# A change to a kernel

A Trainium2 kernel in Tile. Each change is traced through the code before it is run; then its result is given, and at the end why.

## The inputs

From the reference program:

~~~python
D_MODEL = 2048
BATCH = 1
SEQ = 1024
DEPTH = 1
MEM_LEN = 256
EPS = 1e-6
Q_BLOCK = 128
NEG_BIG = 1e9
MLA_HEADS = 8
MLA_NOPE = 128
MLA_ROPE = 64
MLA_V = 128
MLA_Q_RANK = 512
MLA_KV_RANK = 512
ROPE_THETA = 10000.0
NSA_HEADS = 4
NSA_DK = 192
NSA_DV = 128
CMP_LEN = 32
CMP_STRIDE = 16
SLC_LEN = 64
SLC_TOPN = 16
WIN = 512
MEM_HEADS = 4
MEM_DH = 128
MLA_WIDTH = MLA_HEADS * MLA_V
NSA_WIDTH = NSA_HEADS * NSA_DV
MEM_WIDTH = MEM_HEADS * MEM_DH
MIX_WIDTH = MLA_WIDTH + NSA_WIDTH + MEM_WIDTH
IN_SPLITS = (
    MLA_Q_RANK, MLA_KV_RANK, MLA_ROPE, MLA_WIDTH,
    NSA_HEADS * NSA_DK, NSA_DK, NSA_DV, NSA_DK, NSA_DV,
    NSA_DK, NSA_DV, 3 * NSA_HEADS, NSA_WIDTH,
    MEM_WIDTH, MEM_WIDTH,
)
D_IN = sum(IN_SPLITS)
kernel_name = "hybrid_mla_nsa_memory_block"
_drawn_inputs = setup_inputs
def setup_inputs(seed: int = 0) -> dict:
    key = jax.random.key(seed)
    ks = jax.random.split(key, 20)
    def nrm(k, shape, scale):
        return jax.random.normal(k, shape, jnp.float32) * scale
    def gain(k, shape):
        return 1.0 + 0.01 * jax.random.normal(k, shape, jnp.float32)
    return {
        "x": nrm(ks[0], (BATCH, SEQ, D_MODEL), 1.0),
        "mem": nrm(ks[1], (BATCH, MEM_LEN, D_MODEL), 1.0),
        "norm_g": gain(ks[2], (DEPTH, D_MODEL)),
        "w_in": nrm(ks[3], (DEPTH, D_MODEL, D_IN), D_MODEL ** -0.5),
        "q_norm_g": gain(ks[4], (DEPTH, MLA_Q_RANK)),
        "w_uq": nrm(ks[5], (DEPTH, MLA_Q_RANK, MLA_HEADS * (MLA_NOPE + MLA_ROPE)), MLA_Q_RANK ** -0.5),
        "kv_norm_g": gain(ks[6], (DEPTH, MLA_KV_RANK)),
        "w_ukv": nrm(ks[7], (DEPTH, MLA_KV_RANK, MLA_HEADS * (MLA_NOPE + MLA_V)), MLA_KV_RANK ** -0.5),
        "cmp_pe_k": nrm(ks[8], (DEPTH, CMP_LEN, NSA_DK), 0.02),
        "cmp_pe_v": nrm(ks[9], (DEPTH, CMP_LEN, NSA_DV), 0.02),
        "cmp_w1k": nrm(ks[10], (DEPTH, CMP_LEN * NSA_DK, NSA_DK), (CMP_LEN * NSA_DK) ** -0.5),
        "cmp_w2k": nrm(ks[11], (DEPTH, NSA_DK, NSA_DK), NSA_DK ** -0.5),
        "cmp_w1v": nrm(ks[12], (DEPTH, CMP_LEN * NSA_DV, NSA_DV), (CMP_LEN * NSA_DV) ** -0.5),
        "cmp_w2v": nrm(ks[13], (DEPTH, NSA_DV, NSA_DV), NSA_DV ** -0.5),
        "mem_norm_g": gain(ks[14], (DEPTH, D_MODEL)),
        "w_mem_kv": nrm(ks[15], (DEPTH, D_MODEL, 2 * MEM_WIDTH), D_MODEL ** -0.5),
        "w_out": nrm(ks[16], (DEPTH, MIX_WIDTH, D_MODEL), MIX_WIDTH ** -0.5),
        "final_norm_g": gain(ks[17], (D_MODEL,)),
    }
def setup_inputs(seed=0):
    import zlib
    import numpy as np
    out = dict(_drawn_inputs(seed))
    spreads = {}
    factors = {'norm_g': 8.0,
     'q_norm_g': 8.0,
     'kv_norm_g': 8.0,
     'cmp_pe_k': 8.0,
     'cmp_pe_v': 64.0,
     'cmp_w1k': 4.211,
     'cmp_w2k': 4.26,
     'mem_norm_g': 8.0,
     'final_norm_g': 31.896}
    for name, (base, spread) in spreads.items():
        noise = np.random.default_rng([zlib.crc32(name.encode()), seed]).standard_normal(out[name].shape)
        drawn = base * np.exp(spread * noise) if base else spread * noise
        out[name] = __import__('jax').numpy.asarray(drawn.astype(out[name].dtype))
    for name, factor in factors.items():
        out[name] = (out[name] * factor).astype(out[name].dtype)
    return out
~~~

## The kernel

This version passes the check below. Parts that the changes do not touch are left out, as marked.

~~~python
from contextlib import ExitStack
import concourse.bass as bass
from concourse import mybir
from concourse._compat import with_exitstack
F32 = mybir.dt.float32
F32R = mybir.dt.float32r
AF = mybir.ActivationFunctionType
ALU = mybir.AluOpType
AX = mybir.AxisListType
P = 128
SEQ = 1024
DM = 2048
KT = DM // P
NQ = SEQ // P
EPS = 1e-6
BIG = 1e30
QS_MLA = 192.0 ** -0.5
QS_NSA = 192.0 ** -0.5
QS_MEM = 128.0 ** -0.5
SLOPES = [2.0 ** (-2.0 * (h + 1)) for h in range(4)]
KW = 1088
T_CQ = 0
T_CKV = 4
T_KCR = 8
T_KC = 9
T_VC = 10
T_KS = 11
T_KW = 12
T_KSW = 13
T_QM = 14
T_QN = 18
T_QNR = 22
T_ZMLA = 24
T_ZNSA = 32
T_ZMEM = 36
N_TILES = 40
def chunks(w):
    if w <= 512:
        return [(0, w, max(w, 256))]
    f = 384 if w == 640 else 512
    return [(0, f, f), (f, w - f, w - f)]
@with_exitstack
def hybrid_block_kernel(ctx: ExitStack, tc, a, out):
    nc = tc.nc
    V, S, G, PE = nc.vector, nc.scalar, nc.gpsimd, nc.tensor
    cst = ctx.enter_context(tc.tile_pool(name="cst", bufs=1))
    sb = ctx.enter_context(tc.tile_pool(name="sb", bufs=1))
    ps = ctx.enter_context(tc.tile_pool(name="ps", bufs=1, space=bass.MemoryType.PSUM))
    dr = ctx.enter_context(tc.tile_pool(name="dr", bufs=1, space=bass.MemoryType.DRAM))
    uid = [0]
    def nm(s):
        uid[0] += 1
        return f"{s}_{uid[0]}"
    def big(dt=F32R):
        return sb.tile([P, 2048], dt, tag="big", bufs=16, name=nm("big"))
    def whl():
        return (sb.tile([P, KW], F32R, tag="wh", bufs=4, name=nm("wh"))[:, :1024],
                sb.tile([P, KW], F32R, tag="wl", bufs=4, name=nm("wl"))[:, :1024])
    def wraw():
        return sb.tile([P, 1024], F32, tag="wraw", bufs=2, name=nm("wraw"))
    def work(dt=F32):
        return sb.tile([P, 1024], dt, tag="work", bufs=4, name=nm("work"))
    def rs(dt=F32R):
        return sb.tile([P, 1024], dt, tag="rs", bufs=2, name=nm("rs"))
    def small():
        return sb.tile([P, 32], F32, tag="st", bufs=10, name=nm("st"))
    def psS():
        return ps.tile([P, 512], F32, tag="S", bufs=4, name=nm("S"))
    def psT():
        return ps.tile([P, 512], F32, tag="T", bufs=2, name=nm("T"))
    def psO():
        return ps.tile([P, 512], F32, tag="O", bufs=1, name=nm("O"))
    def psJ():
        return ps.tile([P, 512], F32, tag="J", bufs=1, name=nm("J"))
    def load(dst, src):
        nc.sync.dma_start(dst, src)
    def store(dst, src):
        nc.sync.dma_start(dst, src)
    def f(ap):
        return ap.bitcast(F32)
    def lo_of(dst, src, hi, scale=None):
        if scale is None:
            V.tensor_tensor(dst, src, f(hi), op=ALU.subtract)
        else:
            V.scalar_tensor_tensor(dst, src, scale, f(hi), op0=ALU.mult, op1=ALU.subtract)
    def split(hi, lo, src, scale=None):
        if scale is None:
            S.activation(hi, src, AF.Copy)
        else:
            S.activation(hi, src, AF.Copy, scale=scale)
        lo_of(lo, src, hi, scale)
    def mm3(dst, sh, sl, mh, ml, start, stop):
        PE.matmul(dst, sh, mh, start=start, stop=False)
        PE.matmul(dst, sh, ml, start=False, stop=False)
        PE.matmul(dst, sl, mh, start=False, stop=stop)
    def rsqrt(dst, v, s, dim):
        V.tensor_scalar(v, v, 1.0 / dim, EPS, op0=ALU.mult, op1=ALU.add)
        S.activation(s, v, AF.Sqrt)
        V.reciprocal(dst, s)
        V.tensor_tensor(s, v, dst, op=ALU.mult)
        V.tensor_tensor(s, s, dst, op=ALU.mult)
        V.tensor_scalar(s, s, -0.5, 1.5, op0=ALU.mult, op1=ALU.add)
        V.tensor_tensor(dst, dst, s, op=ALU.mult)
    def const(name, shape, dt=F32):
        t = cst.tile(shape, dt, tag=name, name=name)
        load(t, a[name])
        return t
    ng = const("ng", [P, KT])
    def dram(name, shape):
        return dr.tile(shape, F32, name=name)
# ... lines 111 to 117 left out
    qrh = [dram(f"qrh{g}", [P, SEQ]) for g in range(2)]
    qrl = [dram(f"qrl{g}", [P, SEQ]) for g in range(2)]
    ksd = dram("ks", [P, 2048])
    kwd = dram("kw", [P, 2048])
    kswh = dram("kswh", [P, SEQ])
    kswl = dram("kswl", [P, SEQ])
    vsd = dram("vs", [P, 2048])
    vwd = dram("vw", [P, 2048])
    kcd = dram("kc", [P, 256])
    kmd = dram("km", [P, 2048])
    vmd = dram("vm", [P, 2048])
    posd = dram("pos", [64, KW])
    alid = [dram(f"ali{h}", [64, SEQ]) for h in range(4)]
    roped = [dram(f"rope{h}", [64, SEQ]) for h in range(8)]
    zd = [dram(f"z{j}", [P, SEQ]) for j in range(16)]
    ogT = [dram(f"og{j}", [P, SEQ]) for j in range(16)]
    def keep_split(o, dst, n=1024):
        hi, lo = work(F32R), work(F32R)
        split(hi[:, :n], lo[:, :n], o)
        store(dst[0], f(hi[:, :n]))
        store(dst[1], f(lo[:, :n]))
    xt = []
    acc = rs(F32)
    nat = [t[:, :268] for t in (psS(), psS(), psS(), psS(), psT(), psT(), psO(), psJ())]
    for c in range(8):
        wr = wraw()
        load(wr[:, :536], a["w_nat"][c])
        wh, wl = whl()
        split(wh[:, :536], wl[:, :536], wr[:, :536])
        for k in (2 * c, 2 * c + 1):
            xr = work()
            load(xr, a["xT"][k])
            t = big()
            split(t[:, :1024], t[:, 1024:], xr, scale=ng[:, k:k + 1])
            if k == 0:
                S.activation(acc, xr, AF.Square)
            else:
                S.activation(xr, xr, AF.Square)
                G.tensor_tensor(acc, acc, xr, op=ALU.add)
            xt.append(t)
            o = 268 * (k % 2)
            for i in range(NQ):
                mm3(nat[i], t[:, i * P:(i + 1) * P], t[:, 1024 + i * P:1024 + (i + 1) * P],
                    wh[:, o:o + 268], wl[:, o:o + 268], k == 0, k == KT - 1)
    ones = const("ones", [P, P])
    vw = [work(), work(), work()]
    for i in range(NQ):
        d = vw[i // 3][:, (i % 3) * 268:(i % 3) * 268 + 268]
        if i % 2:
            S.activation(d, nat[i], AF.Copy)
        else:
            V.tensor_copy(d, nat[i])
    mg = const("mg", [P, KT])
    R = rs(F32)
    s0 = work()
    Tn = [psT(), psT()]
    rc = psO()
    rcol = cst.tile([P, NQ], F32, name="rcol")
    for n in range(2):
        PE.matmul(Tn[n], ones, acc[:, n * 512:(n + 1) * 512], start=True, stop=True)
    for i in range(NQ):
        PE.matmul(rc[:, 2 * i:2 * i + 2], acc[:, i * P:(i + 1) * P], ones[:, :2], start=True, stop=True)
    rc = rc[:, :16].rearrange("p (i t) -> p i t", t=2)[:, :, 0]
    rsqrt(rcol, rc, small()[:, :NQ], DM)
    for n in range(2):
        h = slice(n * 512, (n + 1) * 512)
        rsqrt(R[:, h], Tn[n], s0[:, h], DM)
    gates = cst.tile([P, NQ, 12], F32, name="gates")
    for n, i0 in enumerate((0, 3, 6)):
        m = min(3, NQ - i0)
        for i in range(i0, i0 + m):
            d = vw[n][:, (i - i0) * 268:(i - i0) * 268 + 268]
            V.tensor_scalar(d, d, rcol[:, i:i + 1], None, op0=ALU.mult)
        v3 = vw[n][:, :m * 268].rearrange("p (i c) -> p i c", c=268)
        S.activation(gates[:, i0:i0 + m, :], v3[:, :, 256:268], AF.Sigmoid)
        hi, lo = whl()
        hi, lo = [t[:, :m * 256].rearrange("p (i c) -> p i c", c=256) for t in (hi, lo)]
        split(hi, lo, v3[:, :, :256])
        for b, dst in enumerate((vsd, vwd)):
            for o, t in ((0, hi), (1024, lo)):
                store(dst[:, o + i0 * P:o + (i0 + m) * P].rearrange("p (i c) -> p i c", c=P), f(t[:, :, b * P:b * P + P]))
    macc = sb.tile([P, 264], F32, tag="z", bufs=2, name="macc")
    kps, vps = [psS() for _ in range(4)], [psJ(), psO()]
    for c in range(4):
        mr = wraw()
        load(mr, a["memT"][c])
        mh, ml = whl()
        for t in range(4):
            k = 4 * c + t
            q = slice(t * 256, t * 256 + 256)
            split(mh[:, q], ml[:, q], mr[:, q], scale=mg[:, k:k + 1])
        S.activation(mr, mr, AF.Square)
        for t in range(4):
            q = slice(t * 256, t * 256 + 256)
            if c == 0 and t == 0:
                G.tensor_copy(macc[:, :256], mr[:, q])
            else:
                G.tensor_tensor(macc[:, :256], macc[:, :256], mr[:, q], op=ALU.add)
        for t in range(4):
            k = 4 * c + t
            wr = wraw()
            load(wr, a["w_mem"][k])
            wh, wl = whl()
            split(wh, wl, wr)
            q = slice(t * 256, t * 256 + 256)
            for h in range(4):
                mm3(kps[h][:, :256], wh[:, h * P:h * P + P], wl[:, h * P:h * P + P],
                    mh[:, q], ml[:, q], k == 0, k == 15)
            for i in range(2):
                o = t * 256 + i * P
                mm3(vps[i], mh[:, o:o + P], ml[:, o:o + P], wh[:, 512:], wl[:, 512:], k == 0, k == 15)
    tm = psT()
    PE.matmul(tm[:, :256], ones, macc[:, :256], start=True, stop=True)
    for i in range(2):
        PE.matmul(tm[:, 256 + 2 * i:258 + 2 * i], macc[:, i * P:(i + 1) * P], ones[:, :2], start=True, stop=True)
    Rm = sb.tile([P, 264], F32, tag="z", bufs=2, name="Rm")
    sw = work()
    rsqrt(Rm[:, :260], tm[:, :260], sw[:, :260], DM)
    t = work()
    for h in range(4):
        q = slice(h * 256, h * 256 + 256)
        V.tensor_tensor(t[:, q], kps[h][:, :256], Rm[:, :256], op=ALU.mult)
    keep_split(t, (kmd[:, :1024], kmd[:, 1024:]))
    t = work()
    for i in range(2):
        V.tensor_scalar(t[:, i * 512:i * 512 + 512], vps[i], Rm[:, 256 + 2 * i:257 + 2 * i], None, op0=ALU.mult)
    keep_split(t, (vmd[:, :1024], vmd[:, 1024:]))
    ident = const("ident", [P, P])
    tri = const("tri", [P, P])
    win = const("win", [P, P])
    cmask = const("cmask", [P, NQ * 64])
    cm01 = const("cm01", [P, 64])
    sel = const("sel", [66, 128])
    qg = const("qg", [P, 4])
    kvg = const("kvg", [P, 4])
    def both(src, dst=None):
        raw = work() if dst is None else dst
        load(raw[:64], src)
        load(raw[64:], src)
        return raw
    def pos_rows():
        t = sb.tile([P, KW], F32R, tag="wh", bufs=4, name=nm("pos"))
        r = wraw()
        for o, n in ((0, 544), (544, 544)):
            load(r[:64, :n], a["posk"][:, o:o + n])
            S.activation(t[:64, o:o + n], r[:64, :n], AF.Copy)
        store(posd, f(t[:64]))
    def ali_rows():
        r = wraw()
        load(r[:64], a["post"])
        for h in range(4):
            t = work(F32R)
            S.activation(t[:64], r[:64], AF.Copy, scale=SLOPES[h])
            store(alid[h], f(t[:64]))
    pes = sb.tile([P, 96], F32, tag="pe", bufs=1, name="pes")
    load(pes, a["pes"])
    hid = sb.tile([P, 264], F32, tag="z", bufs=2, name="hid")
    cmp_ = {}
    def deint(o, key, pe):
        hi = sb.tile([P, KW], F32R, tag="wh", bufs=4, name=nm("dh"))
        lo = sb.tile([P, KW], F32R, tag="wl", bufs=4, name=nm("dl"))
        dh = hi[:, :1056].rearrange("p (l c) -> p l c", c=66)
        dl = lo[:, :1056].rearrange("p (l c) -> p l c", c=66)
        split(dh[:, :, :64], dl[:, :, :64], o.rearrange("p (c l) -> p l c", l=16))
        split(dh[:, :, 64:66], dl[:, :, 64:66], pe.rearrange("p (a l) -> p l a", a=2))
        cmp_[key] = (dh, dl)
    def kc_start():
        raw = work()
        load(raw, cmp_["kc"])
        deint(raw, "k", pes[:, :32])
        cmp_["Yk"] = psJ()
    def kc_rest():
        raw = both(kcrd[:64])
        t = sb.tile([P, KW], F32R, tag="wh", bufs=4, name=nm("dr"))
        rh = t[:, :528].rearrange("p (m c) -> p m c", c=66)
        rl = t[:, 528:1056].rearrange("p (m c) -> p m c", c=66)
        src = raw.rearrange("p (c m t) -> p t m c", m=8, t=2)
        psrc = pes[:, 32:64].rearrange("p (a m t) -> p t m a", a=2, t=2)
        for t in range(2):
            q = slice(64 * t, 64 * t + 64)
            split(rh[q, :, :64], rl[q, :, :64], src[q, t])
            split(rh[q, :, 64:66], rl[q, :, 64:66], psrc[q, t])
        cmp_["r"] = (rh, rl)
    def kc_chunk(c):
        wr = wraw()
        load(wr[:, :768], a["w1k"][c])
        wh, wl = whl()
        split(wh[:, :768], wl[:, :768], wr[:, :768])
        for t in range(2):
            k = 2 * c + t
            sh, sl = cmp_["k"] if k < 16 else cmp_["r"]
            mm3(cmp_["Yk"][:66, :384], sh[:, k % 16, :], sl[:, k % 16, :], wh[:, t * 384:t * 384 + 384],
                wl[:, t * 384:t * 384 + 384], k == 0, k == 23)
    def pre(y, o, n, width):
        t_ = psO()
        for t in range(2):
            PE.matmul(t_[:n, :64], y[:66, t * width + o:t * width + o + n], sel[:, t * 64:t * 64 + 64],
                      start=t == 0, stop=t == 1)
        return t_[:n, :64]
    def kc_mid():
        yk = work()
        S.activation(yk[:66, :384], cmp_["Yk"][:66, :384], AF.Copy)
        S.activation(hid[:, :64], pre(yk, 0, 128, 192), AF.Silu)
        S.activation(hid[:64, 64:128], pre(yk, 128, 64, 192), AF.Silu)
    def kc_end():
        w2 = work()
        load(w2[:, :512], a["w2"][:, :512])
        o = work(F32R)
        t3 = psO()
        PE.matmul(t3[:, :64], w2[:, :128], hid[:, :64], start=True, stop=False)
        PE.matmul(t3[:, :64], w2[:64, 256:384], hid[:64, 64:128], start=False, stop=True)
        split(o[:, :64], o[:, 64:128], t3[:, :64])
        t4 = psO()
        PE.matmul(t4[:, :64], w2[:, 128:256], hid[:, :64], start=True, stop=False)
        PE.matmul(t4[:, :64], w2[:64, 384:512], hid[:64, 64:128], start=False, stop=True)
        split(o[:, 128:192], o[:, 192:256], t4[:, :64])
        store(kcd, f(o[:, :256]))
    def vc_start():
        raw = work()
        load(raw, cmp_["vc"])
        deint(raw, "v", pes[:, 64:96])
        cmp_["Yv"] = psJ()
    def vc_chunk(c):
        wr = wraw()
        load(wr, a["w1v"][c])
        wh, wl = whl()
        split(wh, wl, wr)
        dh, dl = cmp_["v"]
        for t in range(4):
            k = 4 * c + t
            mm3(cmp_["Yv"][:66, :256], dh[:, k, :], dl[:, k, :], wh[:, t * 256:t * 256 + 256],
                wl[:, t * 256:t * 256 + 256], k == 0, k == 15)
    def vc_mid():
        yv = work()
        S.activation(yv[:66, :256], cmp_["Yv"][:66, :256], AF.Copy)
        S.activation(hid[:, 128:192], pre(yv, 0, 128, 128), AF.Silu)
    vcm = cst.tile([P, 2, 128], F32R, name="vcm")
    def vc_end():
        w2 = work()
        load(w2[:, :128], a["w2"][:, 512:])
        t5 = psO()
        PE.matmul(t5[:64, :128], hid[:, 128:192], w2[:, :128], start=True, stop=True)
        G.memset(f(vcm), 0.0)
        split(vcm[:64, 0], vcm[:64, 1], t5[:64, :128])
    cacc = {}
    def c_sum(j):
        g = j // 4
        t = work()
        load(t, cd[j])
        if j % 4 == 0:
            cacc[g] = rs(F32)
            S.activation(cacc[g], t, AF.Square)
        else:
            S.activation(t, t, AF.Square)
            G.tensor_tensor(cacc[g], cacc[g], t, op=ALU.add)
    def c_norm(g):
        r = work()
        s0 = work()
        for n in range(2):
            h = slice(n * 512, (n + 1) * 512)
            t = psT()
            PE.matmul(t, ones, cacc[g][:, h], start=True, stop=True)
            rsqrt(r[:, h], t, s0[:, h], 512)
        store(rd[g], r)
    def c_scale(j):
        r, t = work(), work()
        load(r, rd[j // 4])
        load(t, cd[j])
        V.scalar_tensor_tensor(t, t, (qg if j < 4 else kvg)[:, j % 4:j % 4 + 1], r, op0=ALU.mult, op1=ALU.mult)
        keep_split(t, (cs_d[j][:, :1024], cs_d[j][:, 1024:]))
    def k_rope():
        ka, kb_, t = work(), work(), work()
        x1, x2 = kcrd[64:96], kcrd[96:128]
        for g in range(4):
            load(ka[32 * g:32 * g + 32], x1 if g % 2 == 0 else x2)
            load(kb_[32 * g:32 * g + 32], x2 if g % 2 == 0 else x1)
        load(t, a["kcos"])
        V.tensor_tensor(ka, ka, t, op=ALU.mult)
        t = work()
        load(t, a["ksin"])
        G.tensor_tensor(kb_, kb_, t, op=ALU.mult)
        V.tensor_tensor(ka, ka, kb_, op=ALU.add)
        keep_split(ka, (kped[:, :1024], kped[:, 1024:]))
    def flush(oj, p, O):
        z = sb.tile([P, 264], F32, tag="z", bufs=2, name=nm("z"))[:, :256]
        load(z, zd[oj][:, p * 256:p * 256 + 256])
        og = sb.tile([P, 256], F32, tag="og", bufs=2, name=nm("og"))
        V.tensor_tensor(og, O, z, op=ALU.mult)
        store(ogT[oj][:, p * 256:p * 256 + 256], og)
    def expo(dst, src, m, s):
        S.activation(dst, src, AF.Exp, bias=m, scale=-1.0, accum_out=s)
    def scale_p(p, fcol):
        G.tensor_scalar(p, p, fcol, 1.0, op0=ALU.mult, op1=ALU.mult)
    mem = {}
    def mem_start(h):
        qh, ql = whl()
        load(f(qh), qmd[h][:, :1024])
        load(f(ql), qmd[h][:, 1024:])
        kv = rs()
        load(f(kv[:, :512]).rearrange("p (t c) -> p t c", t=2), kmd.rearrange("p (t x) -> p t x", t=2)[:, :, h * 256:h * 256 + 256])
        for o in range(2):
            load(f(kv[:, 512 + 256 * o:768 + 256 * o]).rearrange("p (k c) -> p k c", k=2),
                 vmd.rearrange("p (t k x) -> p t k x", t=2, k=2)[:, o, :, h * P:h * P + P])
        mem[h] = (qh, ql, kv)
    def mem_pair(h, p):
        qh, ql, kv = mem[h]
        A = psJ()
        for t in range(2):
            c = (2 * p + t) * P
            mm3(A[:, t * 256:t * 256 + 256], qh[:, c:c + P], ql[:, c:c + P], kv[:, :256], kv[:, 256:512], True, True)
        st = small()
        V.tensor_reduce(st[:, 0:2], A.rearrange("p (t c) -> p t c", t=2), axis=AX.X, op=ALU.min)
        Pt = work()
        for t in range(2):
# ... lines 432 to 435 left out
        T = psT()
        for t in range(2):
            for kt in range(2):
                o = kt * 256 + t * P
                PE.transpose(T[:, o:o + P], Pt[:, t * 256 + kt * P:t * 256 + kt * P + P], ident)
        hl = work(F32R)
        split(hl[:, :512], hl[:, 512:], T)
        O = psO()
        for kt in range(2):
            q = slice(kt * 256, kt * 256 + 256)
            mm3(O[:, :256], kv[:, 512 + kt * P:512 + kt * P + P], kv[:, 768 + kt * P:768 + kt * P + P],
                hl[:, q], hl[:, 512 + kt * 256:768 + kt * 256], kt == 0, kt == 1)
        flush(12 + h, p, O[:, :256])
    def wtile(j, half):
        wr = wraw()
        load(wr, a["w_feat"][j][:, half * 1024:(half + 1) * 1024])
        wh, wl = whl()
        split(wh, wl, wr)
        return wh.rearrange("p (k m) -> p k m", k=8), wl.rearrange("p (k m) -> p k m", k=8)
    def proj_k(A, w, k):
        wh, wl = w
        kk = k % 8
        for sw, off, first, last in ((wh, 0, True, False), (wh, 1024, False, False), (wl, 0, False, True)):
            for n in range(2):
                PE.matmul(A[n], sw[:, kk, :], xt[k][:, off + n * 512:off + (n + 1) * 512],
                          start=(k == 0 and first), stop=(k == KT - 1 and last))
    def evac(j, A):
        o = work()
        for n in range(2):
            h = slice(n * 512, (n + 1) * 512)
            if T_QN <= j < T_ZMLA:
                V.scalar_tensor_tensor(o[:, h], A[n], -QS_NSA, R[:, h], op0=ALU.mult, op1=ALU.mult)
            elif T_QM <= j < T_QN:
                V.scalar_tensor_tensor(o[:, h], A[n], -QS_MEM, R[:, h], op0=ALU.mult, op1=ALU.mult)
            else:
                V.tensor_tensor(o[:, h], A[n], R[:, h], op=ALU.mult)
        if j >= T_ZMLA:
            S.activation(o, o, AF.Silu)
            store(zd[j - T_ZMLA], o)
        elif j < 8:
            store(cd[j], o)
        elif j == T_KCR:
            store(kcrd, o)
        elif j in (T_KC, T_VC):
            key = "kc" if j == T_KC else "vc"
            cmp_[key] = dram(key + "raw", [P, SEQ])
            store(cmp_[key], o)
        elif j in (T_KSW, T_QNR, T_QNR + 1):
            hi, lo = (kswh, kswl) if j == T_KSW else (qrh[j - T_QNR], qrl[j - T_QNR])
            keep_split(o, (hi, lo))
        else:
            d = ksd if j == T_KS else kwd if j == T_KW else qnd[j - T_QN] if j >= T_QN else qmd[j - T_QM]
# ... lines 488 to 492 left out
    def at(pos, *fs):
        side.setdefault(pos, []).extend(fs)
# ... lines 495 to 501 left out
        at(5, lambda c=c: kc_chunk(c))
# ... lines 503 to 520 left out
    for n, j in enumerate(order[:-2]):
        A = [psS(), psS()]
# ... lines 523 to 531 left out
    ws = [wtile(j, half) for half in range(2) for j in js]
    for k in range(KT):
        for n in range(2):
            proj_k(As[n], ws[(k // 8) * 2 + n], k)
    for n in range(2):
        evac(js[n], As[n])
    kh_ = [sb.tile([P, KW], F32R, tag="wh", bufs=4, name=nm("ks")) for _ in range(2)]
    kl_ = [sb.tile([P, KW], F32R, tag="wl", bufs=4, name=nm("ks")) for _ in range(2)]
# ... lines 540 to 560 left out
    vs, vw_ = big(), big()
    load(f(vs), vsd)
    load(f(vw_), vwd)
    def scores(d, qm, q1, q2, km, k1, k2, c, k0, n):
        PE.matmul(d, qm[0][:, c:c + P], km[0][:, k0:k0 + n], start=True, stop=False)
        PE.matmul(d, qm[0][:, c:c + P], km[1][:, k0:k0 + n], start=False, stop=False)
        PE.matmul(d, qm[1][:, c:c + P], km[0][:, k0:k0 + n], start=False, stop=False)
        PE.matmul(d, q1[:, c:c + P], k1[:, k0:k0 + n], start=False, stop=False)
        PE.matmul(d, q2[:, c:c + P], k2[:, k0:k0 + n], start=False, stop=True)
    def low(r, n, diag, wmask, m, tmp):
        lo, hi = (P if wmask else 0), (n - P if diag else n)
        init = 3e38
        if hi > lo:
            d = tmp if diag or wmask else m
            V.tensor_reduce(d, r[:, lo:hi], axis=AX.X, op=ALU.min)
            init = d
        if wmask:
            d = tmp if diag else m
            V.tensor_tensor_reduce(r[:, :P], r[:, :P], win, scale=1.0, scalar=init, op0=ALU.add, op1=ALU.min, accum_out=d)
            init = d
        if diag:
            V.tensor_tensor_reduce(r[:, hi:n], r[:, hi:n], tri, scale=1.0, scalar=init, op0=ALU.add, op1=ALU.min, accum_out=m)
    def merge(m, s, e, tot, M, tmp):
        V.tensor_tensor(M, m[:, 0:1], m[:, 1:2], op=ALU.min)
        S.activation(e, m, AF.Exp, bias=M, scale=-1.0)
        V.tensor_tensor(tmp, s, e, op=ALU.mult)
        V.tensor_scalar(tot, tmp[:, 0:1], tmp[:, 1:2], 1e-20, op0=ALU.add, op1=ALU.add)
    def transposes(blocks, pts, half):
        i = 0
        while i < len(blocks):
            s0 = blocks[i][0]
            n = 1
            while i + n < len(blocks) and blocks[i + n][0] == s0 + n and (s0 + n) // 4 == s0 // 4:
                n += 1
            T = psT()
            for t in range(n):
                PE.transpose(T[:, t * P:t * P + P], blocks[i + t][1], ident)
            hi, lo = pts[s0 // 4]
            o = s0 % 4
            src = T[:, :n * P].rearrange("p (b c) -> p b c", c=P)
            dh = hi.rearrange("p (b c) -> p b c", c=256)[:, o:o + n, half * P:half * P + P]
            dl = lo.rearrange("p (b c) -> p b c", c=256)[:, o:o + n, half * P:half * P + P]
            split(dh, dl, src)
            i += n
    def zero_block(pts, slot, half):
        for t in pts[slot // 4]:
            o = (slot % 4) * 256 + half * P
            G.memset(f(t[:, o:o + P]), 0.0)
    def nsa_q(h):
        q = big()
        load(f(q), qnd[h])
        qr = big()
        q1, q2 = qr[:, :1024], qr[:, 1024:]
        g, r0 = h // 2, 64 * (h % 2)
        load(f(q1[:64]), qrh[g][r0:r0 + 64])
        load(f(q1[64:]), qrl[g][r0:r0 + 64])
        load(f(q2[:64]), qrh[g][r0:r0 + 64])
        load(f(q2[64:]), alid[h])
        return (q[:, :1024], q[:, 1024:]), q1, q2
    def nsa_tile(h, q, i, pts, p, ns, w0, nw):
        qm, q1, q2 = q
        half = i % 2
        c = i * P
        st = small()
        P1, P2 = work(), work()
        wS = (i + 1) * P
        if i == 7:
            cs = [(0, 512, 512), (512, 512, 512)]
            cp = (None, 0, 64)
        else:
            n0 = {0: 192, 1: 320, 2: 448, 3: 320}.get(i, 448)
# ... lines 632 to 637 left out
        if i == 7:
            A = psS()
            scores(A[:, :64], qm, q1, q2, ksm, ks1, ks2, c, 0, 64)
            C = A[:, :64]
        sl = []
        for n, (k0, w, wc) in enumerate(cs):
            A = psS()
            if n == 0 and i < 7:
                scores(A[:, :max(256, w + 64)], qm, q1, q2, ksm, ks1, ks2, c, 0, max(256, w + 64))
                C = A[:, :64]
# ... lines 648 to 654 left out
        for k0, w, wc in chunks(wW):
            A = psS()
            scores(A[:, :wc], qm, q1, q2, kwm, kw1, kw2, c, kb * P + k0, wc)
            wn.append((A[:, :w], k0, w))
        tmp = st[:, 25:27]
        V.tensor_tensor_reduce(C, C, cmask[:, i * 64:i * 64 + 64], scale=1.0, scalar=3e38, op0=ALU.add, op1=ALU.min,
                               accum_out=st[:, 0:1])
        for b, (br, Pt, wm) in enumerate(((sl, P1, False), (wn, P2, i >= 4))):
            mc, sc = 1 + 2 * b, 6 + 2 * b
            for n, (r, k0, w) in enumerate(br):
                low(r, w, n == len(br) - 1, wm and n == 0, st[:, mc + n:mc + n + 1], st[:, 27 + b:28 + b])
                expo(Pt[:, k0:k0 + w], r, st[:, mc + n:mc + n + 1], st[:, sc + n:sc + n + 1])
            if b == 0:
                expo(P2[:, 640:704], C, st[:, 0:1], st[:, 5:6])
                G.memset(P2[:, 704:768], 0.0)
                if i == 0:
                    V.tensor_tensor(P2[:, 640:704], P2[:, 640:704], cm01, op=ALU.mult)
                    V.tensor_reduce(st[:, 5:6], P2[:, 640:704], axis=AX.X, op=ALU.add)
                V.tensor_scalar(st[:, 17:18], st[:, 5:6], 1e-20, None, op0=ALU.add)
            if len(br) == 2:
                merge(st[:, mc:mc + 2], st[:, sc:sc + 2], st[:, 13 + 2 * b:15 + 2 * b], st[:, 18 + b:19 + b],
                      st[:, 11 + b:12 + b], tmp)
            else:
                V.tensor_scalar(st[:, 18 + b:19 + b], st[:, sc:sc + 1], 1e-20, None, op0=ALU.add)
        fr = st[:, 20:23]
        V.reciprocal(fr, st[:, 17:20])
        V.tensor_tensor(fr, fr, gates[:, i, 3 * h:3 * h + 3], op=ALU.mult)
        for b, (br, Pt) in enumerate(((sl, P1), (wn, P2))):
            if len(br) == 2:
                e = st[:, 13 + 2 * b:15 + 2 * b]
                V.tensor_scalar(e, e, fr[:, 1 + b:2 + b], None, op0=ALU.mult)
                fs = [e[:, 0:1], e[:, 1:2]]
            else:
                fs = [fr[:, 1 + b:2 + b]]
            for n, (r, k0, w) in enumerate(br):
                scale_p(Pt[:, k0:k0 + w], fs[n])
        scale_p(P2[:, 640:704], fr[:, 0:1])
# ... lines 692 to 701 left out
    for h in range(4):
        q = qn
        for p in range(4):
# ... lines 705 to 716 left out
            O = psO()
            for s in range(nslot):
# ... lines 719 to 725 left out
                o = (s % 4) * 256
                hi, lo = pts[s // 4]
                mm3(O[:, :256], vh, vl, hi[:, o:o + 256], lo[:, o:o + 256], s == 0, s == nslot - 1)
            flush(8 + h, p, O[:, :256])
    def latent(j0):
        ts_ = []
        for k in range(4):
            t = big()
            load(f(t), cs_d[j0 + k])
            ts_.append(t)
        return ts_
    cq = latent(0)
    def latw(src):
        wr = wraw()
        load(wr, src)
        wh, wl = whl()
        split(wh, wl, wr)
        return wh, wl
    ct, sn = rs(F32), rs(F32)
    load(ct, a["qcos"])
    load(sn, a["qsin"])
    for g in range(2):
        wh, wl = latw(a["w_uqr"][g])
        o1, o2, u1, u2 = work(), work(), work(), work()
        for n in range(2):
            h = slice(n * 512, (n + 1) * 512)
            As = [psS(), psS()]
            for t in range(2):
                for k in range(4):
                    o = t * 512 + k * P
                    mm3(As[t], wh[:, o:o + P], wl[:, o:o + P], cq[k][:, h], cq[k][:, 1024 + n * 512:1536 + n * 512],
                        k == 0, k == 3)
            V.tensor_tensor(o1[:, h], As[0], ct[:, h], op=ALU.mult)
            V.tensor_tensor(o2[:, h], As[0], sn[:, h], op=ALU.mult)
            V.tensor_tensor(u1[:, h], As[1], sn[:, h], op=ALU.mult)
            V.tensor_tensor(u2[:, h], As[1], ct[:, h], op=ALU.mult)
            G.tensor_tensor(o1[:, h], o1[:, h], u1[:, h], op=ALU.subtract)
            G.tensor_tensor(o2[:, h], o2[:, h], u2[:, h], op=ALU.add)
        for hh in range(4):
            store(roped[4 * g + hh][:32], o1[32 * hh:32 * hh + 32])
            store(roped[4 * g + hh][32:], o2[32 * hh:32 * hh + 32])
    ckv = latent(4)
    kr = big()
# ... lines 769 to 772 left out
    def lat_pieces(h, prev):
        d = Head()
        pieces = []
        if h % 2 == 0:
            d.vv = (big(), big())
            vw = []
            def vpiece(i2):
                if not vw:
                    vw.extend(latw(a["w_uv"][h // 2]))
                wh, wl = vw
                J = psJ()
                for t in range(2):
                    i = 2 * i2 + t
                    for k in range(4):
                        mm3(J[:, t * 256:t * 256 + 256], ckv[k][:, i * P:(i + 1) * P], ckv[k][:, 1024 + i * P:1024 + (i + 1) * P],
                            wh[:, k * 256:k * 256 + 256], wl[:, k * 256:k * 256 + 256], k == 0, k == 3)
                split(d.vv[0][:, i2 * 512:i2 * 512 + 512], d.vv[1][:, i2 * 512:i2 * 512 + 512], J)
            pieces += [lambda i2=i2: vpiece(i2) for i2 in range(4)]
        else:
            d.vv = prev.vv
        qk = []
        def qkpiece(s, n):
            if not qk:
# ... lines 796 to 799 left out
                raw = both(roped[h])
                d.q1 = rs()
                S.activation(d.q1, raw, AF.Copy)
                lo_of(d.q1[64:], raw[64:], d.q1[64:])
            wh, wl = qk
            src, dst, scale = ((cq, d.qm, -QS_MLA), (ckv, d.km, None))[s]
            J = psJ()
            for k in range(4):
                o = s * 512 + k * P
                mm3(J, wh[:, o:o + P], wl[:, o:o + P],
                    src[k][:, n * 512:(n + 1) * 512], src[k][:, 1024 + n * 512:1024 + (n + 1) * 512], k == 0, k == 3)
            split(dst[0][:, n * 512:(n + 1) * 512], dst[1][:, n * 512:(n + 1) * 512], J, scale=scale)
        pieces += [lambda s=s, n=n: qkpiece(s, n) for s in range(2) for n in range(2)]
        return d, pieces
    def mla_tile(d, i, pts):
        half = i % 2
        st = small()
        Pt = work()
        cs = []
        for k0, w, wc in chunks((i + 1) * P):
            A = psS()
            scores(A[:, :wc], d.qm, d.q1, d.q1, d.km, kr1, kr2, i * P, k0, wc)
            cs.append((A[:, :w], k0, w))
        for n, (r, k0, w) in enumerate(cs):
            low(r, w, n == len(cs) - 1, False, st[:, n:n + 1], st[:, 8:9])
            expo(Pt[:, k0:k0 + w], r, st[:, n:n + 1], st[:, 2 + n:3 + n])
        if len(cs) == 2:
            e = st[:, 4:6]
            merge(st[:, 0:2], st[:, 2:4], e, st[:, 6:7], st[:, 9:10], st[:, 10:12])
            V.reciprocal(st[:, 7:8], st[:, 6:7])
            V.tensor_scalar(e, e, st[:, 7:8], None, op0=ALU.mult)
        else:
            V.tensor_scalar(st[:, 6:7], st[:, 2:3], 1e-20, None, op0=ALU.add)
            V.reciprocal(st[:, 4:5], st[:, 6:7])
        for n, (r, k0, w) in enumerate(cs):
            scale_p(Pt[:, k0:k0 + w], st[:, 4 + n:5 + n])
        if half == 0:
            zero_block(pts, i + 1, 0)
        transposes([(j, Pt[:, j * P:j * P + P]) for j in range(i + 1)], pts, half)
    d, pieces = lat_pieces(0, None)
    for x in pieces:
        x()
    for h in range(8):
        nd, pieces = lat_pieces(h + 1, d) if h < 7 else (None, [])
        for p in range(4):
            for x in pieces[len(pieces) * p // 4:len(pieces) * (p + 1) // 4]:
                x()
            ns = 2 * p + 2
            pts = [whl() for _ in range((ns + 3) // 4)]
            for half in range(2):
                mla_tile(d, 2 * p + half, pts)
            O = psO()
            for s in range(ns):
                o = (s % 4) * 256
                vo = s * 256 + (h % 2) * P
                hi, lo = pts[s // 4]
                mm3(O[:, :256], d.vv[0][:, vo:vo + P], d.vv[1][:, vo:vo + P], hi[:, o:o + 256], lo[:, o:o + 256],
                    s == 0, s == ns - 1)
            flush(h, p, O[:, :256])
# ... lines 859 to 862 left out
    def finish(y, st, row):
        V.tensor_reduce(st[:, 4:5], st[:, 0:4], axis=AX.X, op=ALU.add)
        rsqrt(st[:, 5:6], st[:, 4:5], st[:, 6:7], DM)
        for n in range(2):
            h = slice(n * 1024, (n + 1) * 1024)
            V.scalar_tensor_tensor(y[:, h], y[:, h], st[:, 5:6], gf[:, h], op0=ALU.mult, op1=ALU.mult)
            store(out[row * P:(row + 1) * P, h], y[:, h])
    for g in range(2):
        ogs = []
        for k2 in range(8):
# ... lines 873 to 875 left out
            t = big()
            split(t[:, :1024], t[:, 1024:], raw)
            ogs.append(t)
        ys = [big(F32) for _ in range(4)]
        sts = [small() for _ in range(4)]
        for i in range(4):
            load(ys[i], a["x"][(4 * g + i) * P:(4 * g + i + 1) * P, :])
        def add_x(i, n, ps_):
            y = ys[i][:, n * 512:(n + 1) * 512]
            V.tensor_tensor(y, ps_, y, op=ALU.add)
            sq = work()
            S.activation(sq[:, :512], y, AF.Square, accum_out=sts[i][:, n:n + 1])
        def omm(ps_, c, i, wh, wl):
            for t in range(2):
                o = t * 512 + i * P
                mm3(ps_, ogs[c][:, o:o + P], ogs[c][:, 1024 + o:1024 + o + P],
                    wh[:, t * 512:t * 512 + 512], wl[:, t * 512:t * 512 + 512], 2 * c + t == 0, 2 * c + t == 15)
        for n in range(4):
            accs = [psS() for _ in range(4)] if n % 2 == 0 else [psT(), psT(), psO(), psJ()]
            last = g == 1 and n == 3
            ws = []
            for c in range(8):
# ... lines 898 to 902 left out
                elif last and c == 3:
                    wh, wl = rs(), rs()
                else:
                    wh, wl = whl()
                split(wh, wl, wr)
                ws.append((wh, wl))
                if not last:
# ... lines 910 to 918 left out
def _prep(inp):
    import numpy as np
    c = np.ascontiguousarray
    A = {k: np.asarray(v) for k, v in inp.items()}
    x = A["x"][0]
    w = A["w_in"][0]
    off = np.cumsum([0, 512, 512, 64, 1024, 768, 192, 128, 192, 128, 192, 128, 12, 512, 512, 512])
    cq, ckv, kro, zm, qn, kc, vc, ks, vs, kw, vw, gn, zn, qm, zme = [np.arange(off[i], off[i + 1]) for i in range(15)]
    t = []
    t += [cq[i * 128:i * 128 + 128] for i in range(4)]
# ... lines 929 to 937 left out
    def tiles(w3, cols):
        return c(w3[:, :, cols].transpose(1, 0, 2)).reshape(128, -1)
    r = {}
    r["w_feat"] = np.stack([tiles(w3, f) for f in t])
    wn = w3[:, :, np.concatenate([vs, vw, gn])]
    r["w_nat"] = c(wn.reshape(8, 2, 128, 268).transpose(0, 2, 1, 3)).reshape(8, 128, 536)
    r["xT"] = c(x.T).reshape(16, 128, 1024)
    r["x"] = c(x)
    r["memT"] = c(A["mem"][0].T.reshape(4, 4, 128, 256).transpose(0, 2, 1, 3)).reshape(4, 128, 1024)
    col = lambda g: c(g.reshape(-1, 128).T)
    r["ng"], r["mg"], r["qg"], r["kvg"] = col(A["norm_g"][0]), col(A["mem_norm_g"][0]), col(A["q_norm_g"][0]), col(A["kv_norm_g"][0])
    r["fg"] = c(np.broadcast_to(A["final_norm_g"][None, :], (128, 2048)))
    wm = A["w_mem_kv"][0].reshape(16, 128, 1024)
    r["w_mem"] = c(wm)
# ... lines 952 to 978 left out
    f32 = np.float32
    r["ident"] = np.eye(128, dtype=f32)
    r["ones"] = np.ones((128, 128), f32)
    r["tri"] = np.where(i[None, :] > i[:, None], f32(BIG), f32(0)).astype(f32)
# ... lines 983 to 989 left out
    s0 = ((ch[:, None] == n[None, :]) | (ch[:, None] == 64)) & (n < 63)[None, :]
# ... lines 991 to 1005 left out
def kernel(**inputs):
# ... lines 1007 to 1012 left out
    aps = {k[3:]: nc.dram_tensor(k, v.shape, _mybir.dt.from_np(v.dtype), kind="ExternalInput").ap() for k, v in arrays.items()}
    out = nc.dram_tensor("out", (1024, 2048), F32, kind="ExternalOutput").ap()
# ... lines 1015 to 1019 left out
~~~

## The check

Each version is built for the chip and then run in the instruction-level simulator with its race detector on. The run must end, and the outputs must be finite and agree with the reference within bounds. A version can fail by a data race, a semaphore race, a deadlock, NaN or inf, wrong values, a read of memory that it has not written, or a refusal by the build. The simulator fills memory that was never written with NaN and refuses most reads of bytes that still belong to an earlier tile. Tile gives a tile its slot at its first write; tiles of one tag take their slots in the order in which the code first writes them, while other ready work may be reordered; a deadlock over slots is found when the kernel is built.

## Change 1, to the kernel above

~~~diff
--- before.py
+++ after.py
@@ -160,6 +160,7 @@
                 mm3(nat[i], t[:, i * P:(i + 1) * P], t[:, 1024 + i * P:1024 + (i + 1) * P],
                     wh[:, o:o + 268], wl[:, o:o + 268], k == 0, k == KT - 1)
     ones = const("ones", [P, P])
+    mg = const("mg", [P, KT])
     vw = [work(), work(), work()]
     for i in range(NQ):
         d = vw[i // 3][:, (i % 3) * 268:(i % 3) * 268 + 268]
@@ -167,35 +168,6 @@
             S.activation(d, nat[i], AF.Copy)
         else:
             V.tensor_copy(d, nat[i])
-    mg = const("mg", [P, KT])
-    R = rs(F32)
-    s0 = work()
-    Tn = [psT(), psT()]
-    rc = psO()
-    rcol = cst.tile([P, NQ], F32, name="rcol")
-    for n in range(2):
-        PE.matmul(Tn[n], ones, acc[:, n * 512:(n + 1) * 512], start=True, stop=True)
-    for i in range(NQ):
-        PE.matmul(rc[:, 2 * i:2 * i + 2], acc[:, i * P:(i + 1) * P], ones[:, :2], start=True, stop=True)
-    rc = rc[:, :16].rearrange("p (i t) -> p i t", t=2)[:, :, 0]
-    rsqrt(rcol, rc, small()[:, :NQ], DM)
-    for n in range(2):
-        h = slice(n * 512, (n + 1) * 512)
-        rsqrt(R[:, h], Tn[n], s0[:, h], DM)
-    gates = cst.tile([P, NQ, 12], F32, name="gates")
-    for n, i0 in enumerate((0, 3, 6)):
-        m = min(3, NQ - i0)
-        for i in range(i0, i0 + m):
-            d = vw[n][:, (i - i0) * 268:(i - i0) * 268 + 268]
-            V.tensor_scalar(d, d, rcol[:, i:i + 1], None, op0=ALU.mult)
-        v3 = vw[n][:, :m * 268].rearrange("p (i c) -> p i c", c=268)
-        S.activation(gates[:, i0:i0 + m, :], v3[:, :, 256:268], AF.Sigmoid)
-        hi, lo = whl()
-        hi, lo = [t[:, :m * 256].rearrange("p (i c) -> p i c", c=256) for t in (hi, lo)]
-        split(hi, lo, v3[:, :, :256])
-        for b, dst in enumerate((vsd, vwd)):
-            for o, t in ((0, hi), (1024, lo)):
-                store(dst[:, o + i0 * P:o + (i0 + m) * P].rearrange("p (i c) -> p i c", c=P), f(t[:, :, b * P:b * P + P]))
     macc = sb.tile([P, 264], F32, tag="z", bufs=2, name="macc")
     kps, vps = [psS() for _ in range(4)], [psJ(), psO()]
     for c in range(4):
@@ -226,13 +198,44 @@
             for i in range(2):
                 o = t * 256 + i * P
                 mm3(vps[i], mh[:, o:o + P], ml[:, o:o + P], wh[:, 512:], wl[:, 512:], k == 0, k == 15)
-    tm = psT()
-    PE.matmul(tm[:, :256], ones, macc[:, :256], start=True, stop=True)
-    for i in range(2):
-        PE.matmul(tm[:, 256 + 2 * i:258 + 2 * i], macc[:, i * P:(i + 1) * P], ones[:, :2], start=True, stop=True)
+    ident = const("ident", [P, P])
+    def col_rsqrt(col, sq, n, dim):
+        t = psO()
+        for i in range(n):
+            PE.matmul(t[:, 2 * i:2 * i + 2], sq[:, i * P:(i + 1) * P], ones[:, :2], start=True, stop=True)
+        rsqrt(col, t[:, :2 * n].rearrange("p (i t) -> p i t", t=2)[:, :, 0], small()[:, :n], dim)
+    def spread(dst, col, n):
+        dg = work()
+        for i in range(n):
+            V.tensor_scalar(dg[:, i * P:(i + 1) * P], ident, col[:, i:i + 1], None, op0=ALU.mult)
+        for i0 in range(0, n, 4):
+            t = psT()
+            m = min(4, n - i0)
+            for i in range(i0, i0 + m):
+                PE.matmul(t[:, (i - i0) * P:(i - i0 + 1) * P], ones, dg[:, i * P:(i + 1) * P], start=True, stop=True)
+            S.activation(dst[:, i0 * P:(i0 + m) * P], t[:, :m * P], AF.Copy)
+    rcol = cst.tile([P, NQ], F32, name="rcol")
+    col_rsqrt(rcol, acc, NQ, DM)
+    R = rs(F32)
+    spread(R, rcol, NQ)
+    gates = cst.tile([P, NQ, 12], F32, name="gates")
+    for n, i0 in enumerate((0, 3, 6)):
+        m = min(3, NQ - i0)
+        for i in range(i0, i0 + m):
+            d = vw[n][:, (i - i0) * 268:(i - i0) * 268 + 268]
+            V.tensor_scalar(d, d, rcol[:, i:i + 1], None, op0=ALU.mult)
+        v3 = vw[n][:, :m * 268].rearrange("p (i c) -> p i c", c=268)
+        S.activation(gates[:, i0:i0 + m, :], v3[:, :, 256:268], AF.Sigmoid)
+        hi, lo = whl()
+        hi, lo = [t[:, :m * 256].rearrange("p (i c) -> p i c", c=256) for t in (hi, lo)]
+        split(hi, lo, v3[:, :, :256])
+        for b, dst in enumerate((vsd, vwd)):
+            for o, t in ((0, hi), (1024, lo)):
+                store(dst[:, o + i0 * P:o + (i0 + m) * P].rearrange("p (i c) -> p i c", c=P), f(t[:, :, b * P:b * P + P]))
     Rm = sb.tile([P, 264], F32, tag="z", bufs=2, name="Rm")
-    sw = work()
-    rsqrt(Rm[:, :260], tm[:, :260], sw[:, :260], DM)
+    rmc = small()
+    col_rsqrt(rmc[:, :2], macc, 2, DM)
+    spread(Rm, rmc, 2)
     t = work()
     for h in range(4):
         q = slice(h * 256, h * 256 + 256)
@@ -240,9 +243,8 @@
     keep_split(t, (kmd[:, :1024], kmd[:, 1024:]))
     t = work()
     for i in range(2):
-        V.tensor_scalar(t[:, i * 512:i * 512 + 512], vps[i], Rm[:, 256 + 2 * i:257 + 2 * i], None, op0=ALU.mult)
+        V.tensor_scalar(t[:, i * 512:i * 512 + 512], vps[i], rmc[:, i:i + 1], None, op0=ALU.mult)
     keep_split(t, (vmd[:, :1024], vmd[:, 1024:]))
-    ident = const("ident", [P, P])
     tri = const("tri", [P, P])
     win = const("win", [P, P])
     cmask = const("cmask", [P, NQ * 64])
@@ -371,13 +373,10 @@
             S.activation(t, t, AF.Square)
             G.tensor_tensor(cacc[g], cacc[g], t, op=ALU.add)
     def c_norm(g):
+        col = small()
+        col_rsqrt(col[:, :NQ], cacc[g], NQ, 512)
         r = work()
-        s0 = work()
-        for n in range(2):
-            h = slice(n * 512, (n + 1) * 512)
-            t = psT()
-            PE.matmul(t, ones, cacc[g][:, h], start=True, stop=True)
-            rsqrt(r[:, h], t, s0[:, h], 512)
+        spread(r, col, NQ)
         store(rd[g], r)
     def c_scale(j):
         r, t = work(), work()
~~~

### Trace

1. The hunks, in the diff's order.
 - `mg = const("mg", [P, KT])` moves above the evacuation of `nat`. It is a `cst` tile with its own tag.
 - The block that made `R`, `s0`, `Tn`, `rc`, `rcol`, `gates` and stored `vsd`/`vwd` leaves its place before the memory projection. Tags touched in pools `sb` and `ps`: rs, work, T, O, st, wh, wl.
 - After the memory loop come `ident`, the helpers `col_rsqrt` (tag O, one [P,512] bank, plus `small()`) and `spread` (tag work, tag T). The calls for `rcol` and `R` follow, then the moved `gates` block.
 - `tm` and `sw` go. `Rm` is filled by `spread(Rm, rmc, 2)` after `col_rsqrt(rmc[:, :2], macc, 2, DM)`.
 - The evacuation of `vps[i]` takes its scalar from `rmc[:, i:i + 1]` instead of `Rm[:, 256 + 2 * i:257 + 2 * i]`.
 - The later `ident` load goes.
 - `c_norm` uses `col_rsqrt` and `spread` with `cacc[g]`, n = 8, dim 512.

2. The early `mg` and `ident` loads. `mg` is first read in the memory loop as `mg[:, k:k + 1]`, and its load is written before that. `ident` is first read in `spread`, right after its own `const`. Later readers such as `mem_pair` use the same name, which still exists. No missing definition arises here.

3. Values in `col_rsqrt`. For i = 0 the matmul writes columns 0:2 from `sq[:, 0:128]` as stationary and `ones[:, :2]` as moving, so column 0 at row m is the sum over partitions of sq[., m]. For i = 3 it writes 6:8, and for i = 7 it writes 14:16. Each has `start=True`. By the Trainium skill's PSUM page a first matmul clears written-bits of the bank, not data, so the columns written earlier keep their values, and nothing accumulates here. The rearranged view takes columns 0, 2, ..., 14, which are the eight sums. `rsqrt` then works in place on that PSUM view in float32 on VectorE, which may write 4-byte elements there; ScalarE only reads it. Each two-input VectorE operation has at most one PSUM input: `V.tensor_tensor(s, v, dst)` has v in PSUM and dst in SBUF. The operands are legal.

4. Values in `spread`. For i = 0, `dg[:, 0:128]` is `ident` with row p scaled by col[p, 0]. The product with `ones` puts col[j, 0] in column j on every partition. For n = 8, i0 takes 0 and 4, m is 4, and the columns written are 0:512 of each T tile. For n = 2, m is 2 and columns 0:256 are copied to `Rm[:, :256]`. Those are exactly the columns the key evacuation reads, `Rm[:, :256]`. Columns 256:260 of `Rm` are no longer written, and the only printed reader of them was changed to `rmc`. No unwritten read follows from this.

5. Slots of tag work, bufs=4. `vw` now holds three slots across the whole memory loop. Does the loop take a work tile? It uses `wraw()` and `whl()` only. `dg` in the first `spread` takes the fourth slot. The tiles in `vw` are last read by `split(hi, lo, v3[:, :, :256])`, which waits on `rcol`, and `rcol` needs no work tile. `dg` of the second `spread` can reuse the slot of the first. Tag work by itself makes no cycle.

6. Slots of tags rs, z, wh/wl and T. `acc` holds one rs slot until `col_rsqrt(rcol, acc, ...)`, and `R` takes the other; the later `cacc` tiles come after `acc` is released. Tag z holds `macc` and `Rm`, two of two, and `hid` comes after both have readers finished. The memory loop holds one `mh`/`ml` pair and rotating `wh`/`wl`, at most four slots each, with releases from matmuls that need nothing later. Tag T is used only by `spread` here, and its former users in `nat` are evacuated by the copies before the loop.

7. Slots of tag O, bufs=1. Holders in the order of first write:
 - `nat[6]`, released by its copy into `vw[2]`.
 - `vps[1]`, from `vps = [psJ(), psO()]`. Its first write is `mm3(vps[i], ...)` at c = 0, t = 0, i = 1, and it accumulates until k = 15.
 - `t = psO()` inside `col_rsqrt(rcol, acc, NQ, DM)`.
 - `t = psO()` inside `col_rsqrt(rmc[:, :2], macc, 2, DM)`.
 
 The question is who releases `vps[1]` before the third holder's first write. Its only reader is `V.tensor_scalar(t[:, i * 512:i * 512 + 512], vps[i], rmc[:, i:i + 1], None, op0=ALU.mult)` at i = 1.

8. Following that reader's inputs. It needs `rmc[:, 1:2]`. `rmc` is written by the second `col_rsqrt`, whose `rsqrt` reads its own O tile. That tile needs the single O slot, still held by `vps[1]`. The chain closes: evacuation of `vps[1]` waits on `rmc`, `rmc` waits on the matmuls into the O tile, those matmuls wait on the O slot, and the slot waits on the evacuation of `vps[1]`. The first `col_rsqrt` sits in the same queue for O even earlier, so `rcol` stalls too.

9. Could reordering help? Letting a `col_rsqrt` tile take O before `vps[1]` would break the cycle. Tiles of one tag are first written in code order, and the `vps[1]` matmul at k = 0 is written before both helper calls. For `rmc` it would also be impossible by data: `macc` is finished only after all four memory chunks' sums, which the VectorE/GpSimd side could do early, but the O order still puts `vps[1]` first. In the version before the change, `rc = psO()` was written and consumed before `vps[1]`, and the memory sums used `tm = psT()`, a tag with two free slots. That is why the O slot sufficed then.

10. Other psO uses. `c_norm` takes O for the length of one `rsqrt`. In `mem_pair` and `pre` the O tile is read by operations that depend on no later O tile, in the printed lines. Part of `mem_pair` and the placing of the side work are left out, so nothing further is claimed there. `col = small()` is one of ten st slots and is consumed by `spread`. In `c_norm` the value is the same row of factors as before, so no fault in values shows.

11. Weighing. The memory-side O cycle does not depend on timing: bufs=1, one holder, and its only release lies downstream of the next two holders. Such a cycle over slots is found while the kernel is built, before any value is computed. No operand illegality or unwritten read was found that could come earlier. The forecast is a deadlock over the single O bank, met first at `col_rsqrt(rcol, acc, NQ, DM)` waiting for `vps[1]`.

Verdict before the run: it deadlocks (chance of passing: 2 in 100).

### Result

The version deadlocked.

~~~text
DeadlockException: Deadlock detected!
Tile O_135_1183 (needed by I-1184, InstMatmult from kernel.py::205) is waiting for a slot of tag 'O' of pool 'ps' (bufs=1); all of that tag's slots are held by O_74_727.
Tile wraw_169_1432 (needed by I-1433, InstDMACopy from kernel.py::76) is waiting for a slot of tag 'wraw' of pool 'sb' (bufs=2); all of that tag's slots are held by wraw_160_1318, wraw_163_1372.
If the tiles on a line above must be live at the same time, raise bufs= for their tag or give some of them another tag.
  line 1014, in kernel: with _tile.TileContext(nc) as tc:
~~~

## Trying a fix

Steps 7 and 8 found this: O_74_727 is vps[1], and O_135_1183 is the bank of the first col_rsqrt, refused at bufs=1. The wraw line is a backlog behind it. Moving the helper to T supplies a bank; S, J and O all hold memory projections.

~~~diff
--- before.py
+++ after.py
@@ -201,5 +201,5 @@
     ident = const("ident", [P, P])
     def col_rsqrt(col, sq, n, dim):
-        t = psO()
+        t = psT()
         for i in range(n):
             PE.matmul(t[:, 2 * i:2 * i + 2], sq[:, i * P:(i + 1) * P], ones[:, :2], start=True, stop=True)
~~~

Tag T has two banks, both free once nat[4] and nat[5] are copied. The helper's bank is released after its rsqrt, and the banks of spread after their copies, so no T tile waits on a later one. vps[1] can then be evacuated through rmc. The added risks are T's rotation in c_norm, which used T before the change, and a fault that the deadlock hid, such as rounding in spread. Both look small. Chance of passing: 90 in 100.

The patched version passed the check.

The run confirms that the single O slot was the fault and that no other fault in the build or the values lay behind it for this check; the patched version was not run on a chip. The patch cures the cycle and keeps the whole change; `col_rsqrt` now shares T's two slots with `spread`. That the wraw line is "a backlog behind it" is likely, but it rests on left-out lines.

## Why change 1 failed

The deciding rule is in the message: a tile waits while all slots of its tag are held, here one slot of tag O. Its holder, `vps[1]`, was just as long-lived before the change. What protected it was that `rc = psO()` was written and read ahead of it, and that the memory sums used `tm = psT()`. No O tile stood between `vps[1]` and its reader.

On a chip. The build stops while the instructions are being ordered, so no program exists and nothing reaches a chip.

The trace in hindsight. Steps 7 and 8 decided it and hold. Step 9 has one false remark, that the sums of all four memory chunks are something "the VectorE/GpSimd side could do early". With four `wh` slots, `mh` and the weights of t = 0, 1, 2 fill the tag. The t = 3 split must wait for a release by the chunk's matmuls, the k = 0 write to `vps[1]` among them. The next chunk's `mh` comes behind it in tag wh, and that chunk's squares overwrite `mr` only after the splits into `mh` have read it. Only the first chunk's sums can come early, so `macc` cannot be finished before `vps[1]` holds O. The conclusion is unaffected. Step 9's remark that a `col_rsqrt` tile taking O before `vps[1]` would break the cycle does not hold for the tile of the first call: with only the first moved ahead, `rmc` would still wait for the slot that `vps[1]` holds. The trace did not foresee the wraw line. The pass of the patched version agrees with the finding of steps 3 to 6 that values and the other tags were sound. No deciding step rested on left-out lines.

To carry over. When a change puts a new tile of a one-slot tag after an accumulator of that tag, check that no remaining write or read of the accumulator waits on that tile, either through data or through a chain of slots.
